# A change to a kernel

A Trainium2 kernel in raw Bass. Each change is traced through the code before it is run; then its result is given, and at the end why.

## The inputs

From the reference program:

~~~python
D_MODEL = 1024
BATCH = 1
SEQ = 256
DEPTH = 2
CHUNK = 64
Q_BLOCK = 128
ROPE_THETA = 500000.0
NORM_EPS = 1e-6
NEG_INF = -1e30
N_EVEN = (DEPTH + 1) // 2
N_ODD = DEPTH // 2
H_A = 8
Q_LORA = 256
KV_LORA = 128
NOPE_A = 64
ROPE_A = 32
V_A = 64
H_B = 8
DH_B = 64
ROT_B = DH_B // 4
H_IDX = 8
D_IDX = 32
ROT_IDX = D_IDX // 4
TOPK_MAX = 256
EVEN_SPLIT_SIZES = (Q_LORA, KV_LORA, ROPE_A, H_B * DH_B, H_B * DH_B, H_B * DH_B, H_IDX * D_IDX, D_IDX, H_IDX)
IN_EVEN = sum(EVEN_SPLIT_SIZES)
MIX_EVEN = H_A * V_A + H_B * DH_B
H_C = 8
DH_C = 64
ROT_C = DH_C // 4
IN_ODD = 3 * H_C * 2 * DH_C
MIX_ODD = H_C * 2 * DH_C
D_FF = 2816
N_EXP = 8
TOP_E = 2
D_FF_E = 3584
kernel_name = 'hybrid_mla_dsa_diffattn_moe_streaming'
_drawn_inputs = setup_inputs
def setup_inputs(seed: int = 0) -> dict:
    key = jax.random.key(seed)
    keys = jax.random.split(key, 32)
    kl = [keys[i] for i in range(32)]
    f32 = jnp.float32
    def w(i, shape, fan_in):
        return jax.random.normal(kl[i], shape, f32) * fan_in ** -0.5
    def gain(i, shape):
        return 1.0 + 0.02 * jax.random.normal(kl[i], shape, f32)
    E, O = N_EVEN, N_ODD
    return {
        'x': jax.random.normal(kl[0], (BATCH, SEQ, D_MODEL), f32),
        'ev_norm_mix': gain(1, (E, D_MODEL)),
        'ev_w_in': w(2, (E, D_MODEL, IN_EVEN), D_MODEL),
        'ev_g_q_lat': gain(3, (E, Q_LORA)),
        'ev_w_uq': w(4, (E, Q_LORA, H_A * (NOPE_A + ROPE_A)), Q_LORA),
        'ev_g_kv_lat': gain(5, (E, KV_LORA)),
        'ev_w_ukv': w(6, (E, KV_LORA, H_A * (NOPE_A + V_A)), KV_LORA),
        'ev_g_idx_k': gain(7, (E, D_IDX)),
        'ev_w_out': w(8, (E, MIX_EVEN, D_MODEL), MIX_EVEN),
        'ev_norm_ffn': gain(9, (E, D_MODEL)),
        'ev_w_gate': w(10, (E, D_MODEL, D_FF), D_MODEL),
        'ev_w_up': w(11, (E, D_MODEL, D_FF), D_MODEL),
        'ev_w_down': w(12, (E, D_FF, D_MODEL), D_FF),
        'od_norm_mix': gain(13, (O, D_MODEL)),
        'od_w_qkv': w(14, (O, D_MODEL, IN_ODD), D_MODEL),
        'od_lambda_q1': 0.1 * jax.random.normal(kl[15], (O, DH_C), f32),
        'od_lambda_k1': 0.1 * jax.random.normal(kl[16], (O, DH_C), f32),
        'od_lambda_q2': 0.1 * jax.random.normal(kl[17], (O, DH_C), f32),
        'od_lambda_k2': 0.1 * jax.random.normal(kl[18], (O, DH_C), f32),
        'od_g_sub': gain(19, (O, 2 * DH_C)),
        'od_w_out': w(20, (O, MIX_ODD, D_MODEL), MIX_ODD),
        'od_norm_ffn': gain(21, (O, D_MODEL)),
        'od_w_router': w(22, (O, D_MODEL, N_EXP), D_MODEL),
        'od_w_gate_e': w(23, (O, N_EXP, D_MODEL, D_FF_E), D_MODEL),
        'od_w_up_e': w(24, (O, N_EXP, D_MODEL, D_FF_E), D_MODEL),
        'od_w_down_e': w(25, (O, N_EXP, D_FF_E, D_MODEL), D_FF_E),
        'final_norm': gain(26, (D_MODEL,)),
    }
def setup_inputs(seed=0):
    import zlib
    import numpy as np
    out = dict(_drawn_inputs(seed))
    spreads = {}
    factors = {'ev_g_q_lat': 3.838,
     'od_norm_mix': 2.691,
     'final_norm': 22.131,
     'od_lambda_k1': 3.233,
     'od_lambda_k2': 5.143,
     'od_g_sub': 3.308,
     'od_norm_ffn': 3.071}
    for name, (base, spread) in spreads.items():
        noise = np.random.default_rng([zlib.crc32(name.encode()), seed]).standard_normal(out[name].shape)
        drawn = base * np.exp(spread * noise) if base else spread * noise
        out[name] = __import__('jax').numpy.asarray(drawn.astype(out[name].dtype))
    for name, factor in factors.items():
        out[name] = (out[name] * factor).astype(out[name].dtype)
    return out
~~~

## The kernel

This version passes the check below. Parts that the changes do not touch are left out, as marked.

~~~python
import math
from contextlib import ExitStack
import concourse.bass as bass
from concourse import mybir
ALU = mybir.AluOpType
ACT = mybir.ActivationFunctionType
AX = mybir.AxisListType
F32 = mybir.dt.float32
F32R = mybir.dt.float32r
I32 = mybir.dt.int32
U32 = mybir.dt.uint32
P = 128
S, D = 256, 1024
T = S // P
KC = D // P
EPS = 1e-6
# ... lines 17 to 19 left out
H = 8
NOPE, ROPE_A, V_A = 64, 32, 64
# ... lines 22 to 24 left out
D_FF, D_FF_E, N_EXP = 2816, 3584, 8
# ... lines 26 to 32 left out
RAW, HL = 7, 3
TW = 2048
# ... lines 35 to 40 left out
T_MOE = T_OUT1 + 4
AHEAD = 3
# ... lines 43 to 55 stand in the diff
def ffn_tiles(n):
# ... lines 57 to 66 left out
def job_tiles(n):
    if n == 0:
        return [0, 1], [2, 3], []
    b = 4 + 6 * (n - 1)
    if n < E_STEPS:
        return [b, b + 1], [b + 2, b + 3], [b + 4, b + 5]
    return [], [], [b, b + 1]
def trunk(nc, a):
    x_in, consts_in, rope_in, out = a["x"], a["consts"], a["rope"], a["out"]
    with ExitStack() as ctx:
        base = 16512
        limit = 229368
        def at(name, offset, shape, dt=F32):
            return nc.alloc_sbuf_tensor_at(name, shape, dt, offset=offset).ap()
        top = [base]
        def sb(name, shape, dt=F32):
            size = 4
            for n in shape[1:]:
                size *= n
            o = top[0]
            top[0] = (o + size + 31) // 32 * 32
            assert top[0] <= limit, (name, top[0])
            return at(name, o, shape, dt), o
        def sem(name):
            return ctx.enter_context(nc.semaphore(name))
        raw, _ = sb("raw", [P, RAW, TW])
        w_hi, _ = sb("w_hi", [P, HL, TW], F32R)
        w_lo, _ = sb("w_lo", [P, HL, TW], F32R)
        x, _ = sb("x_sb", [P, T, D])
        xt_hi, xt_at = sb("xt_hi", [P, KC, S], F32R)
        xt_lo, _ = sb("xt_lo", [P, KC, S], F32R)
        z, z_at = sb("z", [P, T, ZW])
        qa, qa_at = sb("qa", [P, T, H, NOPE + ROPE_A])
        ka, ka_at = sb("ka", [P, T, H, NOPE + ROPE_A])
        qk_t, qk_at = sb("qk_t", [P, 2, KC, S])
# ... lines 102 to 104 left out
        pt, _ = sb("pt", [P, 2, 2, P])
        cst, _ = sb("cst", [P, N_CONST])
        rope, _ = sb("rope_sb", [P, T, N_ROT])
        key_mask, _ = sb("key_mask", [P, T, S])
        gains, _ = sb("gains", [P, N_GAINS])
        stat, _ = sb("stat", [P, 96])
        sums, _ = sb("sums", [P, 64])
        peak, _ = sb("peak", [P, 4, 2])
# ... lines 113 to 120 stand in the diff
        lat_hi = at("lat_hi", qk_at, [P, 3, S], F32R)
        lat_lo = at("lat_lo", qk_at + 3072, [P, 3, S], F32R)
        qb_t = at("qb_t", xt_at + 4096, [P, 4, S])
        kb_t = at("kb_t", xt_at + 12288, [P, 4, S])
        ob_hi = at("ob_hi", qk_at, [P, 4, S], F32R)
# ... lines 126 to 138 left out
        xg_tok = at("xg_tok", xt_at + 8192, [P, D])
        zeros = at("zeros", qa_at, [P, D])
        gain_row = at("gain_row", idx_at, [P, D])
        y_hi = at("y_hi", qa_at, [P, D], F32R)
        y_lo = at("y_lo", qa_at + 4096, [P, D], F32R)
# ... lines 144 to 153 stand in the diff
        wr = at("wr", pr_at + 4096, [P, KC, N_EXP])
        wr_hi = at("wr_hi", pr_at + 4352, [P, KC, N_EXP], F32R)
        wr_lo = at("wr_lo", pr_at + 4608, [P, KC, N_EXP], F32R)
        final_gain = at("final_gain", pr_at, [P, D])
# ... lines 158 to 160 left out
        junk = at("junk", sc_at + 2048, [P, D])
        ident = cst[:, K_ID:K_ID + P]
        iota = cst[:, K_IOTA:K_IOTA + P]
        tri = cst[:, K_TRI:K_TRI + P]
        iota_e = cst[:, K_E:K_E + 8]
        ones, _ = sb("ones", [P, P])
        ones_r, _ = sb("ones_r", [P, P], F32R)
        tri_r, _ = sb("tri_r", [P, P], F32R)
        iota_1, _ = sb("iota_1", [P, P])
        chose_r, _ = sb("chose_r", [P, T, 8], F32R)
        hidden = [cst[:, K_HID:K_HID + P], cst[:, K_HID + P:K_HID + P + S]]
        B = [nc.alloc_psum_tensor(f"bank{i}", [P, 512], F32).ap() for i in range(8)]
# ... lines 173 to 179 left out
        tile_used = sem("tile_used")
# ... lines 181 to 183 left out
        squares = sem("squares")
        var_ready = sem("var_ready")
        root_ready = sem("root_ready")
# ... lines 187 to 190 left out
        inv_ready = sem("inv_ready")
# ... lines 192 to 194 left out
        o_t = sem("o_t")
        o_filled_hi = sem("o_filled_hi")
# ... lines 197 to 240 left out
        hi_gathered = sem("hi_gathered")
# ... lines 242 to 248 stand in the diff
        m_t = sem("m_t")
        m_thi = sem("m_thi")
        m_tlo = sem("m_tlo")
        sel_ready = sem("sel_ready")
# ... lines 253 to 255 left out
        sel_turned = sem("sel_turned")
        sel_t_ready = sem("sel_t_ready")
        y_hi_ready = sem("y_hi_ready")
        y_lo_ready = sem("y_lo_ready")
        scattered = sem("scattered")
        added = sem("added")
        late_landed = sem("late_landed")
        zeros_set = sem("zeros_set")
        rows_cleared = sem("rows_cleared")
        gain_row_landed = sem("gain_row_landed")
        rows_scaled = sem("rows_scaled")
# ... lines 267 to 273 stand in the diff
        w_in, w_out0, w_qkv, w_out1 = a["ev_w_in"][0], a["ev_w_out"][0], a["od_w_qkv"][0], a["od_w_out"][0]
# ... lines 275 to 318 left out
        def _(sp):
            sp.dma_start(x[:, :, :], x_in[0].rearrange("(b p) d -> p b d", p=P)).then_inc(x_landed, 16)
            for i, (chunks, width, src) in enumerate(PRE):
# ... lines 322 to 328 stand in the diff
                for n in range(E_STEPS + 1):
                    g, u, d = job_tiles(n)
                    srcs = [gate_w[:, 4 * k:4 * k + 4, 512 * n:512 * n + 512] for k in range(len(g))]
                    srcs += [up_w[:, 4 * k:4 * k + 4, 512 * n:512 * n + 512] for k in range(len(u))]
# ... lines 333 to 339 stand in the diff
                            s = (T_MOE + i) % RAW
                            sp.wait_ge(lo_ready, j * JOB + T_MOE + i - RAW + 1)
# ... lines 342 to 361 stand in the diff
        def _(act):
            act.dma_start(cst[:, :], consts_in).then_inc(cst_landed, 16)
            act.dma_start(gain_rows[G_MIX0:G_MIX0 + 8, :], a["ev_norm_mix"][0].rearrange("(c p) -> c p", p=P)).then_inc(mix_landed, 16)
            def hi_part(i, size=None):
                size = size_of[i] if size is None else size
                act.wait_ge(raw_landed[i % RAW], 16 * (i // RAW + 1))
                if i >= HL:
                    act.wait_ge(tile_used, i - HL + 1)
                act.activation(w_hi[:, i % HL, 0:size], raw[:, i % RAW, 0:size], ACT.Copy).then_inc(hi_ready, 1)
            def job_hi(j, i):
                g = T_MOE + i
                act.wait_ge(raw_landed[g % RAW], j * (16 * JOB // RAW) + 16 * (g // RAW + 1))
                act.wait_ge(tile_used, j * JOB + g - HL + 1)
                act.activation(w_hi[:, g % HL, :], raw[:, g % RAW, :], ACT.Copy).then_inc(hi_ready, 1)
            counts = {"squares": 0, "var": 0}
            def token_squares(col):
                for b in range(T):
                    if b:
                        act.wait_ge(squares, counts["squares"])
                    act.activation(junk, x[:, b], ACT.Square, scale=1.0 / 32, accum_out=stat[:, col + b:col + b + 1])\
                       .then_inc(squares, 1)
                    counts["squares"] += 1
            def root(c0, n):
                counts["var"] += 1
                act.wait_ge(var_ready, counts["var"])
                act.activation(stat[:, c0:c0 + n], stat[:, c0:c0 + n], ACT.Sqrt).then_inc(root_ready, 1)
# ... lines 388 to 675 left out
            for b in range(T):
                act.wait_ge(xn_split_lo, b + 1)
                act.activation(xn[:, b], xn[:, b], ACT.Copy, scale=stat[:, 6 + b:7 + b]).then_inc(rows_scaled, 1)
            act.wait_ge(chosen, 2)
            act.activation(moe_s[:, 32:34], moe_s[:, 32:34], ACT.Exp).then_inc(gate_exp, 1)
            def take_next(j):
                act.wait_ge(tile_used, j * JOB + T_MOE + job_tiles(E_STEPS - 1)[1][-1] + 1)
                for k in range(2):
# ... lines 684 to 694 stand in the diff
                        if i >= AHEAD:
                            job_hi(j, i)
                    if g:
                        act.wait_ge(tile_used, j * JOB + T_MOE + g[-1] + 1)
                        if n:
                            act.wait_ge(m_h, j * E_STEPS + n)
# ... lines 701 to 707 stand in the diff
                           .then_inc(m_thi, 1)
                    if n == E_STEPS:
                        job_hi(j, d[1])
# ... lines 711 to 729 stand in the diff
                    ("ev_norm_ffn", G_FFN0, 8), ("od_norm_mix", G_MIX1, 8), ("od_g_sub", G_SUB, 1),
# ... lines 731 to 734 left out
            pool.dma_start(g_idx, a["ev_g_idx_k"].to_broadcast([P, D_IDX])).then_inc(small_landed, 16)
            for k, name in enumerate(("od_lambda_q1", "od_lambda_k1", "od_lambda_q2", "od_lambda_k2")):
                pool.dma_start(lam_in[:, k], a[name].to_broadcast([P, DH])).then_inc(small_landed, 16)
            pool.memset(ones[:, :], 1.0).then_inc(ones_set, 1)
# ... lines 739 to 743 left out
            def rotate(qk, n):
# ... lines 745 to 755 left out
                pool.tensor_tensor(x1, x1, t2, ALU.subtract)
                pool.tensor_tensor(x2, x2, t1, ALU.add).then_inc(qk_roped, 1)
            rotate(z[:, :, Q_B:V_B].rearrange("p b (n d) -> p b n d", n=2 * H), 2 * H)
            pool.wait_ge(x_added, 1)
            pool.memset(zeros, 0.0).then_inc(zeros_set, 1)
# ... lines 761 to 766 stand in the diff
# ... lines 767 to 769 left out
            for n in range(2 * H):
# ... lines 771 to 773 left out
                pool.tensor_scalar(p_1, p_1, stat[:, COEF + n:COEF + n + 1], None, ALU.mult).then_inc(weighed, 1)
                pool.wait_ge(weighed, n + 1)
                pool.tensor_tensor(p_0, p_0, p_1, ALU.add).then_inc(mixed, 1)
# ... lines 777 to 782 left out
            pool.dma_start(final_gain[:, :], a["final_norm"].rearrange("(o d) -> o d", o=1).to_broadcast([P, D]))\
                .then_inc(late_landed, 16)
            pool.dma_start(gain_row, a["od_norm_ffn"].to_broadcast([P, D])).then_inc(gain_row_landed, 16)
            pool.wait_ge(rows_scaled, T)
            pool.wait_ge(rows_known, 1)
            pool.wait_ge(rows_cleared, 16 * COLS)
            for b in range(T):
# ... lines 790 to 795 stand in the diff
            def link(ins):
                steps[0] += 1
                ins.then_inc(v_step, 1)
                dve.wait_ge(v_step, steps[0])
            def lo_part(i):
                size = size_of[i]
                dve.wait_ge(hi_ready, i + 1)
                dve.tensor_tensor(w_lo[:, i % HL, 0:size], raw[:, i % RAW, 0:size], w_hi[:, i % HL, 0:size].bitcast(F32),
                                  ALU.subtract).then_inc(lo_ready, 1)
            def job_lo(j, i):
                g = T_MOE + i
                dve.wait_ge(hi_ready, j * JOB + g + 1)
                dve.tensor_tensor(w_lo[:, g % HL, :], raw[:, g % RAW, :], w_hi[:, g % HL, :].bitcast(F32), ALU.subtract)\
                   .then_inc(lo_ready, 1)
            counts = {"squares": 0, "root": 0, "chunks": 0, "inverse": 0}
            def inverse_root(c0, n, squared, scale=1.0):
                counts["squares"] += squared
                dve.wait_ge(squares, counts["squares"])
                dve.tensor_scalar(stat[:, c0:c0 + n], stat[:, c0:c0 + n], scale, EPS, ALU.mult, ALU.add).then_inc(var_ready, 1)
                counts["root"] += 1
                dve.wait_ge(root_ready, counts["root"])
                dve.reciprocal(stat[:, c0:c0 + n], stat[:, c0:c0 + n]).then_inc(inv_ready, 1)
                counts["inverse"] += 1
                dve.wait_ge(inv_ready, counts["inverse"])
# ... lines 820 to 1147 left out
            turn(18, 2, lambda g: turn_c(1, 0, g))
            head_norm(0, 2)
            turn(20, 2, lambda g: turn_c(1, 1, g))
            lo_part(T_OUT1)
            dve.wait_ge(rows_cleared, 16 * COLS)
            def beside_second(i):
                if i == 1:
                    qkv_unit(5)
                elif i == 2:
# ... lines 1157 to 1170 left out
            dve.tensor_scalar(iota_1, iota, 1.0, None, ALU.add).then_inc(iota_ready, 1)
            dve.wait_ge(wr_split, 4)
            dve.tensor_tensor(wr_lo[:, :, :], wr[:, :, :], wr_hi[:, :, :].bitcast(F32), ALU.subtract).then_inc(wr_split_lo, 1)
# ... lines 1174 to 1176 left out
            def gain_rows_of(b):
                dve.wait_ge(x_added, 6 + 2 * b)
                dve.tensor_tensor(xn[:, b], x[:, b], gain_row, ALU.mult).then_inc(rows_gained, 1)
            gain_rows_of(0)
            fill_block(0, lambda c: G_FFN1 + c)
# ... lines 1182 to 1193 stand in the diff
                    e = dve.tensor_tensor(xg_lo[:, 4 * k:4 * k + 4, :], B[1 + 2 * k].rearrange("p (c t) -> p c t", c=4),
                                          xg_hi[:, 4 * k:4 * k + 4, :].bitcast(F32), ALU.subtract)
                e.then_inc(xg_lo_ready, 1)
            def small(c, n=16):
                return moe_s[:, c:c + n]
# ... lines 1199 to 1208 stand in the diff
                link(dve.max(top[:, b], lg[:, b]))
                link(dve.max_index(top_i[:, b], top[:, b], lg[:, b]))
                link(dve.tensor_copy(pick[:, b], top_i[:, b, 0:2]))
                dve.tensor_scalar(pick_0[:, b], iota_e, pick[:, b, 0:1], None, ALU.is_equal)
                link(dve.tensor_scalar(tmp[:, b], iota_e, pick[:, b, 1:2], None, ALU.is_equal))
                dve.tensor_tensor(chose_r[:, b], pick_0[:, b], tmp[:, b], ALU.add).then_inc(chosen, 1)
# ... lines 1215 to 1220 left out
            chose = chose_r[:, :, :].bitcast(F32)
# ... lines 1222 to 1225 left out
            for b in range(T):
                one = dve.tensor_scalar(sel[:, b, :], iota_1, spot[:, b, 0:1], None, ALU.is_equal)
            one.then_inc(sel_ready, 1)
            for b in range(T):
                dve.wait_ge(xn_split, b + 1)
# ... lines 1231 to 1294 stand in the diff
                    if d:
                        dve.wait_ge(m_thi, j * E_STEPS + n)
# ... lines 1297 to 1342 stand in the diff
                pe.matmul(out_ap, l_hi, r_hi, start=first, stop=False)
                pe.matmul(out_ap, l_hi, r_lo, start=False, stop=False)
                return pe.matmul(out_ap, l_lo, r_hi, start=False, stop=last)
# ... lines 1346 to 1798 left out
            def gather_first(part, half):
# ... lines 1800 to 1803 left out
                m.then_inc(hi_gathered if part is xn_hi else gathered, 1)
            def turn_next(j):
                pe.wait_ge(x_rows_landed, j * 16 + 16)
                for half in range(2):
# ... lines 1808 to 1815 stand in the diff
            pe.wait_ge(sel_ready, 1)
# ... lines 1817 to 1819 left out
# ... lines 1820 to 1828 stand in the diff
                        pe.wait_ge(hi_ready, j * JOB + g + 1)
# ... lines 1830 to 1832 left out
                        pe.wait_ge(lo_ready, j * JOB + g + 1)
# ... lines 1834 to 1836 left out
                        m.then_inc(tile_used, 1)
                def turn_h(n):
# ... lines 1839 to 1846 stand in the diff
                pe.wait_ge(xg_lo_ready, j + 1)
                for n in range(E_STEPS + 1):
                    g, u, d = job_tiles(n)
                    if g:
# ... lines 1851 to 1858 stand in the diff
                        if n:
                            pe.wait_ge(m_h, j * E_STEPS + n)
# ... lines 1861 to 1866 stand in the diff
# ... lines 1867 to 1869 left out
                            pe.wait_ge(lo_ready, j * JOB + k + 1)
                            for c in range(4):
                                m = with_lo(B[5 + half][:, :], ht_hi[:, c, turned(n - 1)], lo_of(k, c, 512), n == E_STEPS and c == 3)
# ... lines 1873 to 1892 stand in the diff
# ... lines 1893 to 1919 left out
    return c, np.concatenate(r, axis=1).astype(np.float32)
# ... lines 1921 to 1936 left out
~~~

## The check

Each version is built for the chip and then run in the instruction-level simulator with its race detector on. The run must end, and the outputs must be finite and agree with the reference within bounds. A version can fail by a data race, a semaphore race, a deadlock, NaN or inf, wrong values, a read of memory that it has not written, or a refusal by the build. The simulator fills memory that was never written with NaN and refuses most reads of bytes that still belong to an earlier tile. The race detector takes semaphore waits and drains, with what follows from them, as order. Queue order serves between TensorE's matmuls and transposes, except in the row-tile case below; on another engine it does not order a compute instruction's write after an earlier compute instruction's read, whatever the distance. It also counts as data races, when nothing orders them, two engines on one PSUM bank and 32-partition quadrant, reads included; two matmuls from different row tiles of one tiling mode into one bank and quadrant; and two Pool instructions in which different Q7 cores both read or both write the same 16 partitions, the cores being counted from each operand's start partition. A wait on an engine's compute instruction covers its earlier compute instructions. Most reads of SBUF or PSUM bytes last written under another tensor's name are refused, padding included.

## Change 1, to the kernel above

~~~diff
--- before.py
+++ after.py
@@ -43,13 +43,15 @@
 E_STEPS = D_FF_E // 512
 JOB = 6 * E_STEPS
 MAX_OVER = 3
-COLS = N_EXP + MAX_OVER + 1
-SLOTS = COLS * P
+COLS = N_EXP + MAX_OVER
+SLOTS = (COLS + 1) * P
+EMPTY = COLS * P
+LAST = N_EXP - 1
 FILL_FFN, FILL_QKV, FILL_MOE = 8, 24, 40
 QKV_COLS = [0, 1024, 2048, 512, 1536, 2560]
 NEXT_X = 20
 assert JOB % RAW == 0 and JOB % HL == 0
-COEF, RECIP_1, HEAD_MS, LAM, NEG_LAM = 16, 32, 64, 80, 84
+COEF, RECIP_1, HEAD_MS, LAM, NEG_LAM, LAST_MS = 16, 32, 64, 80, 84, 88
 G_MIX0, G_QL, G_KV, G_FFN0, G_MIX1, G_SUB, G_FFN1, N_GAINS = 0, 8, 10, 11, 19, 27, 28, 36
 K_ID, K_IOTA, K_TRI, K_HID, K_E, N_CONST = 0, 128, 256, 384, 768, 776
 R_16, R_8, R_4, N_ROT = 0, 32, 48, 56
@@ -113,8 +115,9 @@
         recip, _ = sb("recip", [P, 8])
         top8, _ = sb("top8", [P, 8])
         over, _ = sb("over", [P, 5], I32)
-        rows, _ = sb("rows", [P, 2 * T], U32)
+        rows, _ = sb("rows", [P, 4 * T], U32)
         x_rows = nc.dram_tensor("x_rows", [SLOTS, D], F32, kind="Internal").ap()
+        y_rows = nc.dram_tensor("y_rows", [SLOTS, D], F32, kind="Internal").ap()
         xn = at("xn", z_at + 16384, [P, T, D])
         sg = at("sg", z_at, [P, T, 512])
         hh = at("hh", z_at + 4096, [P, T, 512])
@@ -144,10 +147,9 @@
         sel = at("sel", qa_at + 8192, [P, T, P], F32R)
         sel_t = at("sel_t", qa_at + 9216, [P, S], F32R)
         ident_r = at("ident_r", qa_at + 10240, [P, P], F32R)
-        place = at("place", qa_at + 10752, [P, T, COLS])
-        gate = at("gate", qa_at + 10752 + 96, [P, T, COLS])
-        place_now = at("place_now", qa_at + 10944, [P, T])
-        gate_now = at("gate_now", qa_at + 10976, [P, T])
+        y = at("y", qa_at, [P, D])
+        y_got = at("y_got", qk_at, [P, 2 * T, D])
+        gained = at("gained", xt_at + 8192, [P, 512])
         moe_s = at("moe_s", pr_at + 4928, [P, 240])
         top_i = at("top_i", pr_at + 4864, [P, T, 8], U32)
         over_s = at("over_s", sc_at + 1024, [P, 144])
@@ -242,7 +244,11 @@
         rows_gained = sem("rows_gained")
         gate_exp = sem("gate_exp")
         places = sem("places")
-        place_copied = sem("place_copied")
+        y_out = sem("y_out")
+        y_stored = sem("y_stored")
+        y_rows_known = sem("y_rows_known")
+        y_got_landed = sem("y_got_landed")
+        rows_all_stored = sem("rows_all_stored")
         routed = sem("routed")
         m_silu = sem("m_silu")
         m_h = sem("m_h")
@@ -267,7 +273,9 @@
         rows_known = sem("rows_known")
         rows_sent = sem("rows_sent")
         x_rows_landed = sem("x_rows_landed")
+        half_gained = sem("half_gained")
         done = sem("done")
+        done_1 = sem("done_1")
         stored = sem("stored")
         def col_tile(w, half, c0, width):
             return w.rearrange("(c p) f -> p c f", p=P)[:, 4 * half:4 * half + 4, c0:c0 + width]
@@ -322,7 +330,7 @@
                 if i >= RAW:
                     sp.wait_ge(lo_ready, i - RAW + 1)
                 sp.dma_start(slot(raw, i % RAW, chunks, width), src).then_inc(raw_landed[i % RAW], 16)
-            def load(j, e, wanted):
+            def load(j, e, wanted, last=False):
                 gate_w = a["od_w_gate_e"][0, bass.ds(e, 1)].rearrange("o (c p) f -> p (o c) f", p=P)
                 up_w = a["od_w_up_e"][0, bass.ds(e, 1)].rearrange("o (c p) f -> p (o c) f", p=P)
                 down_w = a["od_w_down_e"][0, bass.ds(e, 1)].rearrange("o (c p) f -> p (o c) f", p=P)
@@ -333,7 +341,7 @@
                     srcs += [down_w[:, 4 * n - 4:4 * n, 512 * k:512 * k + 512] for k in range(len(d))]
                     for i, src in zip(g + u + d, srcs):
                         if i in wanted:
-                            if i == NEXT_X:
+                            if i == NEXT_X and not last:
                                 sp.wait_ge(rows_sent, 16 * 2 * T)
                                 sp.wait_ge(gathered, j * 2 + 2)
                                 sp.dma_start(xg_tok, x_rows[bass.ds((j + 1) * P, P)]).then_inc(x_rows_landed, 16)
@@ -342,20 +350,20 @@
                             sp.dma_start(slot(raw, s, 4, 512), src).then_inc(raw_landed[s], 16)
             head, rest = range(2), range(2, JOB)
             load(0, 0, head)
-            with sp.Fori(0, N_EXP - 1) as j:
+            with sp.Fori(0, LAST - 1) as j:
                 load(j, j, rest)
                 load(j + 1, j + 1, head)
-            load(N_EXP - 1, N_EXP - 1, rest)
-            sp.wait_ge(routed, 1)
+            load(LAST - 1, LAST - 1, rest)
+            sp.wait_ge(routed, 2)
             n_over = sp.value_load(over[0:1, 0:1], min_val=0, max_val=MAX_OVER)
-            load(N_EXP, sp.value_load(over[0:1, 1:2], min_val=0, max_val=N_EXP - 1), head)
+            load(LAST, sp.value_load(over[0:1, 1:2], min_val=0, max_val=N_EXP - 1), head)
             with sp.If(n_over > 0):
                 with sp.Fori(0, n_over) as i:
-                    load(i + N_EXP, sp.value_load(over[0:1, bass.ds(i + 1, 1)], min_val=0, max_val=N_EXP - 1), rest)
-                    load(i + (N_EXP + 1), sp.value_load(over[0:1, bass.ds(i + 2, 1)], min_val=0, max_val=N_EXP - 1), head)
-            load(n_over + N_EXP, 0, range(2, AHEAD))
+                    load(i + LAST, sp.value_load(over[0:1, bass.ds(i + 1, 1)], min_val=0, max_val=N_EXP - 1), rest)
+                    load(i + N_EXP, sp.value_load(over[0:1, bass.ds(i + 2, 1)], min_val=0, max_val=N_EXP - 1), head)
+            load(n_over + LAST, LAST, rest, last=True)
             for b in range(T):
-                sp.wait_ge(done, b + 1)
+                sp.wait_ge(done if b == 0 else done_1, 2 - b)
                 sp.dma_start(out[0].rearrange("(b p) d -> b p d", p=P)[b], x[:, b]).then_inc(stored, 16)
             sp.wait_ge(stored, 16 * T)
         @block.scalar
@@ -684,11 +692,7 @@
                     act.wait_ge(gathered, j * 2 + 2 + k + 1)
                     act.activation(xg_hi[:, 4 * k:4 * k + 4, :], B[1 + 2 * k].rearrange("p (c t) -> p c t", c=4), ACT.Copy)\
                        .then_inc(xg_hi_ready, 1)
-            def take_turned(j):
-                act.wait_ge(sel_turned, j + 1)
-                act.activation(sel_t[:, :], B[7][:, 0:S], ACT.Copy).then_inc(sel_t_ready, 1)
-            take_turned(0)
-            def job(j):
+            def job(j, last=False):
                 for n in range(E_STEPS + 1):
                     g, u, d = job_tiles(n)
                     for i in g + u:
@@ -701,7 +705,8 @@
                         act.activation(sg[:, 0], B[0][:, :], ACT.Silu).then_inc(m_silu, 1)
                     if n == E_STEPS:
                         job_hi(j, d[0])
-                        take_next(j)
+                        if not last:
+                            take_next(j)
                     if d:
                         act.wait_ge(m_t, j * E_STEPS + n)
                         act.activation(ht_hi[:, :, turned(n - 1)], B[4].rearrange("p (c t) -> p c t", c=4), ACT.Copy)\
@@ -711,19 +716,44 @@
                     elif d:
                         for i in d:
                             job_hi(j, i)
+                    if last and n == 1:
+                        act.wait_ge(y_stored, j * 16 + 16)
+                        act.activation(stat[:, 92:93], ones[:, 0:1], ACT.Copy).then_inc(rows_all_stored, 1)
+                    if last and n == 4:
+                        act.wait_ge(sel_turned, 1)
+                        act.activation(sel_t[:, :], B[7][:, 0:S], ACT.Copy).then_inc(sel_t_ready, 1)
+            def leave(j):
+                act.wait_ge(y_stored, j * 16 + 16)
                 for i in range(AHEAD):
                     if i:
                         act.wait_ge(tile_used, j * JOB + T_MOE + JOB - 2 + i)
-                        act.activation(y_hi[:, 512 * (i - 1):512 * i], B[4 + i][:, :], ACT.Copy).then_inc(y_hi_ready, 1)
+                        act.activation(y[:, 512 * (i - 1):512 * i], B[4 + i][:, :], ACT.Copy).then_inc(y_out, 1)
                     job_hi(j + 1, i)
-                take_turned(j + 1)
+                act.wait_ge(y_out, j * 2 + 4)
+                act.dma_start(y_rows[bass.ds(j * P, P)], y).then_inc(y_stored, 16)
             act.wait_ge(routed, 1)
             n_over = act.value_load(over[0:1, 0:1], min_val=0, max_val=MAX_OVER)
-            with act.Fori(0, n_over + N_EXP) as j:
+            with act.Fori(0, n_over + LAST) as j:
                 job(j)
-            act.wait_ge(added, n_over * 4 + 4 * N_EXP + 1)
-            token_squares(14)
-            root(14, 2)
+                leave(j)
+            end = n_over + LAST
+            job(end, last=True)
+            act.activation(stat[:, 93:94], ones[:, 0:1], ACT.Sqrt)
+            for k in range(2):
+                act.wait_ge(tile_used, end * JOB + T_MOE + JOB - 1 + k)
+                act.activation(y_hi[:, 512 * k:512 * k + 512], B[5 + k][:, :], ACT.Copy).then_inc(y_hi_ready, 1)
+            for k in range(4):
+                b, half = k % 2, k // 2
+                act.wait_ge(added, k + 1)
+                if half:
+                    act.wait_ge(squares, counts["squares"] - 1)
+                act.activation(junk[:, 512 * b:512 * b + 512], x[:, b, 512 * half:512 * half + 512], ACT.Square, scale=1.0 / 32,
+                               accum_out=stat[:, LAST_MS + k:LAST_MS + k + 1]).then_inc(squares, 1)
+                counts["squares"] += 1
+            root(LAST_MS, 2)
+            act.wait_ge(inv_ready, 9)
+            act.wait_ge(half_gained, 1)
+            act.activation(x[:, 0, 0:512], gained, ACT.Copy, scale=stat[:, LAST_MS:LAST_MS + 1]).then_inc(done, 1)
         @block.gpsimd
         def _(pool):
             gain_names = [("ev_g_q_lat", G_QL, 2), ("ev_g_kv_lat", G_KV, 1),
@@ -761,6 +791,7 @@
             pool.wait_ge(zeros_set, 1)
             for k in range(COLS):
                 pool.dma_start(x_rows[k * P:k * P + P], zeros).then_inc(rows_cleared, 16)
+            pool.dma_start(y_rows[EMPTY:EMPTY + 1], zeros[0:1]).then_inc(y_stored, 16)
             def rotate_unit(k):
                 c0 = QKV_COLS[k]
                 pool.wait_ge(unit_out[11 + k], 2)
@@ -790,6 +821,11 @@
                 for k in range(2):
                     pool.indirect_dma_start(x_rows, bass.IndirectOffsetOnAxis(ap=rows[:, 2 * b + k:2 * b + k + 1], axis=0), xn[:, b], None)\
                         .then_inc(rows_sent, 16)
+            pool.wait_ge(y_rows_known, 1)
+            pool.wait_ge(rows_all_stored, 1)
+            for k in range(2 * T):
+                pool.indirect_dma_start(y_got[:, k], None, y_rows, bass.IndirectOffsetOnAxis(ap=rows[:, 2 * T + k:2 * T + k + 1], axis=0))\
+                    .then_inc(y_got_landed, 16)
         @block.vector
         def _(dve):
             steps = [0]
@@ -1182,12 +1218,6 @@
             add_out(1, 1)
             gain_rows_of(1)
             fill_block(1, lambda c: G_FFN1 + c)
-            def select(j):
-                dve.tensor_copy(place_now[:, :], place[:, :, bass.ds(j, 1)].rearrange("p b o -> p (b o)")).then_inc(place_copied, 1)
-                dve.wait_ge(place_copied, j)
-                for b in range(T):
-                    e = dve.tensor_scalar(sel[:, b, :], iota, place_now[:, b:b + 1], None, ALU.is_equal)
-                e.then_inc(sel_ready, 1)
             def take_next(j):
                 for k in range(2):
                     dve.wait_ge(xg_hi_ready, j * 2 + 2 + k + 1)
@@ -1199,10 +1229,9 @@
             def pair(c):
                 return small(c).rearrange("p (b e) -> p b e", b=T)
             lg, top, gap, pick = pair(0), pair(16), small(32, 2), small(40, 4).rearrange("p (b k) -> p b k", b=T)
-            chose, mix, tmp, spot, pick_0 = pair(48), pair(64), pair(80), pair(96), pair(184)
-            cnt, ov, cum, rank, number = (small(c, 8) for c in (112, 120, 128, 136, 168))
+            tmp, spot, pick_0 = pair(80), pair(96), pair(184)
+            ov, cum, rank, number, last_at = (small(c, 8) for c in (120, 128, 136, 168, 176))
             this, over_e = (over_s[:, c:c + 24].rearrange("p (o e) -> p o e", o=MAX_OVER) for c in (0, 24))
-            over_place, over_gate = (over_s[:, c:c + 48].rearrange("p (b o e) -> p b o e", b=T, o=MAX_OVER) for c in (48, 96))
             def two_best(b):
                 dve.wait_ge(logits, b + 1)
                 link(dve.tensor_copy(lg[:, b], B[b][:, 0:8]))
@@ -1231,64 +1260,77 @@
                 dve.scalar_tensor_tensor(xn_lo[:, b], xn[:, b], stat[:, 6 + b:7 + b], xn_hi[:, b].bitcast(F32),
                                          ALU.mult, ALU.subtract).then_inc(xn_split_lo, 1)
             dve.wait_ge(counted, 1)
-            link(dve.tensor_copy(cnt, B[5][:, 0:8]))
+            link(dve.tensor_scalar(ov, B[5][:, 0:8], float(P), None, ALU.is_gt))
+            link(dve.tensor_tensor_scan(cum, ones[:, 0:8], ov, 0.0, ALU.mult, ALU.add))
+            dve.tensor_copy(over[:, 0:1], cum[:, 7:8]).then_inc(routed, 1)
             for b in range(T):
                 link(dve.scalar_tensor_tensor(spot[:, b], B[6 + b][:, 0:8], 1.0, chose[:, b], ALU.add, ALU.mult))
-            link(dve.tensor_scalar(ov, cnt, float(P), None, ALU.is_gt))
-            link(dve.tensor_tensor_scan(cum, ones[:, 0:8], ov, 0.0, ALU.mult, ALU.add))
-            link(dve.tensor_tensor(rank, cum, ov, ALU.mult))
-            link(dve.memset(number, 0.0))
-            dve.tensor_copy(number[:, 0:1], cum[:, 7:8])
-            for o in range(MAX_OVER):
-                one = dve.tensor_scalar(this[:, o], rank, float(o + 1), None, ALU.is_equal)
-            link(one)
-            link(dve.tensor_tensor(over_e, this, iota_e.unsqueeze(1).to_broadcast([P, MAX_OVER, 8]), ALU.mult))
-            link(dve.tensor_reduce(number[:, 1:1 + MAX_OVER], over_e, AX.X, ALU.add))
-            dve.tensor_copy(over[:, :], number[:, 0:5]).then_inc(routed, 1)
+            dve.wait_ge(routed, 1)
+            n_over = dve.value_load(over[0:1, 0:1], min_val=0, max_val=MAX_OVER)
             for k in range(2):
                 dve.wait_ge(gathered, k + 1)
                 one = dve.tensor_copy(xg_lo[:, 4 * k:4 * k + 4, :], B[2 * k].rearrange("p (c t) -> p c t", c=4))
             one.then_inc(xg_lo_ready, 1)
             job_lo(0, 2)
-            link(dve.memset(place[:, :, :], -1.0))
-            link(dve.memset(gate[:, :, :], 0.0))
-            link(dve.tensor_scalar(place[:, :, 0:8], spot, -1.0, None, ALU.add))
-            dve.wait_ge(gate_exp, 1)
-            link(dve.tensor_scalar(small(34, 2), gap, 1.0, None, ALU.add))
-            link(dve.reciprocal(small(36, 2), small(34, 2)))
-            for b in range(T):
-                link(dve.scalar_tensor_tensor(mix[:, b], tmp[:, b], moe_s[:, 32 + b:33 + b], pick_0[:, b], ALU.mult, ALU.add))
-                link(dve.tensor_scalar(mix[:, b], mix[:, b], moe_s[:, 36 + b:37 + b], None, ALU.mult))
-            dve.tensor_copy(gate[:, :, 0:8], mix)
-            for b in range(T):
-                dve.tensor_tensor(over_place[:, b], this, spot[:, b].unsqueeze(1).to_broadcast([P, MAX_OVER, 8]), ALU.mult)
-                one = dve.tensor_tensor(over_gate[:, b], this, mix[:, b].unsqueeze(1).to_broadcast([P, MAX_OVER, 8]), ALU.mult)
+            link(dve.tensor_tensor(rank, cum, ov, ALU.mult))
+            for o in range(MAX_OVER):
+                one = dve.tensor_scalar(this[:, o], rank, float(o + 1), None, ALU.is_equal)
             link(one)
-            dve.tensor_reduce(place[:, :, N_EXP:N_EXP + MAX_OVER], over_place, AX.X, ALU.add)
-            link(dve.tensor_reduce(gate[:, :, N_EXP:N_EXP + MAX_OVER], over_gate, AX.X, ALU.add))
-            link(dve.tensor_scalar(place[:, :, N_EXP:N_EXP + MAX_OVER], place[:, :, N_EXP:N_EXP + MAX_OVER], -1.0 - P, None, ALU.add))
+            link(dve.tensor_tensor(over_e, this, iota_e.unsqueeze(1).to_broadcast([P, MAX_OVER, 8]), ALU.mult))
+            dve.memset(number[:, MAX_OVER:MAX_OVER + 1], 0.0)
+            dve.tensor_reduce(number[:, 0:MAX_OVER], over_e, AX.X, ALU.add)
+            link(dve.tensor_scalar(last_at[:, 0:MAX_OVER + 1], iota[:, 0:MAX_OVER + 1], cum[:, 7:8], float(LAST), ALU.is_equal, ALU.mult))
+            dve.tensor_tensor(over[:, 1:MAX_OVER + 2], number[:, 0:MAX_OVER + 1], last_at[:, 0:MAX_OVER + 1], ALU.add).then_inc(routed, 1)
             first_row, moved = small(144, 8), small(152, 8)
             row_of, moved_of = pair(200), over_s[:, 0:16].rearrange("p (b e) -> p b e", b=T)
             row_at = small(216, 2 * T)
-            dve.tensor_scalar(first_row, iota_e, float(P), -1.0, ALU.mult, ALU.add)
-            link(dve.tensor_tensor(moved, rank, iota_e, ALU.subtract))
-            link(dve.tensor_scalar(moved, moved, float(P), float((N_EXP - 2) * P), ALU.mult, ALU.add))
+            link(dve.tensor_scalar(first_row, iota_e, float(P), -1.0, ALU.mult, ALU.add))
+            link(dve.scalar_tensor_tensor(first_row[:, LAST:N_EXP], cum[:, 7:8], float(P), first_row[:, LAST:N_EXP], ALU.mult, ALU.add))
+            link(dve.scalar_tensor_tensor(moved, rank, float(P), first_row, ALU.mult, ALU.subtract))
             for b in range(T):
-                dve.scalar_tensor_tensor(moved_of[:, b], spot[:, b], float(P), moved, ALU.is_gt, ALU.mult)
-                link(dve.tensor_tensor(row_of[:, b], spot[:, b], first_row, ALU.add))
+                dve.tensor_tensor(row_of[:, b], spot[:, b], first_row, ALU.add)
+            link(dve.tensor_scalar(moved, moved, float((N_EXP - 3) * P - 1), None, ALU.add))
+            for b in range(T):
+                one = dve.scalar_tensor_tensor(moved_of[:, b], spot[:, b], float(P), moved, ALU.is_gt, ALU.mult)
+            link(one)
             link(dve.tensor_tensor(row_of, row_of, moved_of, ALU.add))
-            for b in range(T):
-                for k, one in enumerate((pick_0, tmp)):
-                    link(dve.tensor_tensor_reduce(moved_of[:, b], one[:, b], row_of[:, b], 1.0, 0.0, ALU.mult, ALU.add,
-                                                  row_at[:, 2 * b + k:2 * b + k + 1]))
-            dve.tensor_copy(rows[:, :], row_at).then_inc(rows_known, 1)
-            dve.wait_ge(routed, 1)
-            dve.engine_nop().then_inc(added, 1)
-            def job(j):
+            def pick_rows():
+                for b in range(T):
+                    for k, one in enumerate((pick_0, tmp)):
+                        link(dve.tensor_tensor_reduce(moved_of[:, b], one[:, b], row_of[:, b], 1.0, 0.0, ALU.mult, ALU.add,
+                                                      row_at[:, 2 * b + k:2 * b + k + 1]))
+            pick_rows()
+            dve.tensor_copy(rows[:, 0:2 * T], row_at).then_inc(rows_known, 1)
+            def rows_to_add():
+                spot_7, row_7 = spot[:, :, LAST], row_of[:, :, LAST]
+                absent = small(112, 2)
+                link(dve.tensor_scalar(absent, row_7, -1.0, float(EMPTY), ALU.mult, ALU.add))
+                link(dve.scalar_tensor_tensor(absent, spot_7, float(P), absent, ALU.is_le, ALU.mult))
+                link(dve.tensor_tensor(row_7, row_7, absent, ALU.add))
+                pick_rows()
+                dve.tensor_copy(rows[:, 2 * T:4 * T], row_at).then_inc(y_rows_known, 1)
+            gate_0, gate_1, gate_7, part_7 = (small(c, 2) for c in (36, 38, 44, 46))
+            def gates():
+                dve.wait_ge(gate_exp, 1)
+                link(dve.tensor_scalar(small(34, 2), gap, 1.0, None, ALU.add))
+                link(dve.reciprocal(gate_0, small(34, 2)))
+                link(dve.tensor_tensor(gate_1, gate_0, gap, ALU.mult))
+                dve.tensor_tensor(gate_7, gate_0, pick_0[:, :, LAST], ALU.mult)
+                link(dve.tensor_tensor(part_7, gate_1, tmp[:, :, LAST], ALU.mult))
+                link(dve.tensor_tensor(gate_7, gate_7, part_7, ALU.add))
+            def select_last():
+                for b in range(T):
+                    one = dve.tensor_scalar(sel[:, b, :], iota_1, spot[:, b, LAST:N_EXP], None, ALU.is_equal)
+                one.then_inc(sel_ready, 1)
+            def add_rows(b, k):
+                dve.wait_ge(y_got_landed, 16 * 2 * T)
+                link(dve.scalar_tensor_tensor(x[:, b], y_got[:, 2 * b + k], small(36 + 2 * k + b, 1), x[:, b], ALU.mult, ALU.add))
+            def job(j, last=False):
+                early = job_tiles(1)[0][0]
                 for n in range(E_STEPS + 1):
                     g, u, d = job_tiles(n)
                     for i in g + u:
-                        if i >= AHEAD:
+                        if i >= AHEAD and i != early:
                             job_lo(j, i)
                     if n == E_STEPS:
                         job_lo(j, d[0])
@@ -1297,46 +1339,63 @@
                         dve.tensor_tensor(ht_lo[:, :, turned(n - 1)], B[4].rearrange("p (c t) -> p c t", c=4),
                                           ht_hi[:, :, turned(n - 1)].bitcast(F32), ALU.subtract).then_inc(m_tlo, 1)
                     if n == E_STEPS:
-                        take_next(j)
+                        if not last:
+                            take_next(j)
                         job_lo(j, d[1])
                     elif d:
                         for i in d:
                             job_lo(j, i)
+                    if n == 0:
+                        job_lo(j, early)
                     if g:
                         dve.wait_ge(tile_used, j * JOB + T_MOE + u[-1] + 1)
                         dve.wait_ge(m_silu, j * E_STEPS + n + 1)
                         if n:
                             dve.wait_ge(m_t, j * E_STEPS + n)
                         dve.tensor_tensor(hh[:, 0], sg[:, 0], B[2][:, :], ALU.mult).then_inc(m_h, 1)
-                    if n == 3:
-                        dve.wait_ge(sel_turned, j + 1)
-                        dve.tensor_copy(gate_now[:, :], gate[:, :, bass.ds(j, 1)].rearrange("p b o -> p (b o)"))
-                        select(j + 1)
-                for k in range(2):
-                    dve.wait_ge(y_hi_ready, j * 2 + k + 1)
-                    dve.tensor_tensor(y_lo[:, 512 * k:512 * k + 512], B[5 + k][:, :],
-                                      y_hi[:, 512 * k:512 * k + 512].bitcast(F32), ALU.subtract).then_inc(y_lo_ready, 1)
-                    if k == 0:
-                        job_lo(j + 1, 0)
-                for k in range(4):
-                    b, half = k % 2, k // 2
-                    part = x[:, b, 512 * half:512 * half + 512]
-                    dve.wait_ge(scattered, j * 4 + k + 1)
-                    if k == 0:
-                        dve.wait_ge(added, j * 4 + 1)
-                    dve.scalar_tensor_tensor(part, B[SCATTER_BANKS[k]][:, :], gate_now[:, b:b + 1], part, ALU.mult, ALU.add)\
-                       .then_inc(added, 1)
-                    if k == 0:
-                        job_lo(j + 1, 1)
-                job_lo(j + 1, 2)
-            n_over = dve.value_load(over[0:1, 0:1], min_val=0, max_val=MAX_OVER)
-            with dve.Fori(0, n_over + N_EXP) as j:
+                    if last:
+                        if n == 0:
+                            rows_to_add()
+                        elif n == 1:
+                            select_last()
+                        elif n == 2:
+                            gates()
+                        elif n < 7:
+                            add_rows(*divmod(n - 3, 2))
+            dve.engine_nop().then_inc(y_out, 2)
+            with dve.Fori(0, n_over + LAST) as j:
                 job(j)
-            inverse_root(14, 2, 2)
+                for i in range(AHEAD):
+                    job_lo(j + 1, i)
+            job(n_over + LAST, last=True)
             dve.wait_ge(late_landed, 32)
-            for b in range(T):
-                dve.scalar_tensor_tensor(x[:, b], x[:, b], stat[:, 14 + b:15 + b], final_gain[:, :], ALU.mult, ALU.mult)\
-                   .then_inc(done, 1)
+            def add_scattered(k):
+                b, half = k % 2, k // 2
+                part = x[:, b, 512 * half:512 * half + 512]
+                dve.wait_ge(scattered, k + 1)
+                dve.scalar_tensor_tensor(part, B[SCATTER_BANKS[k]][:, :], gate_7[:, b:b + 1], part, ALU.mult, ALU.add).then_inc(added, 1)
+            for k in range(2):
+                dve.wait_ge(y_hi_ready, k + 1)
+                dve.tensor_tensor(y_lo[:, 512 * k:512 * k + 512], B[5 + k][:, :],
+                                  y_hi[:, 512 * k:512 * k + 512].bitcast(F32), ALU.subtract).then_inc(y_lo_ready, 1)
+                if k == 0:
+                    add_scattered(0)
+            for k in range(1, 4):
+                add_scattered(k)
+            dve.wait_ge(added, 4)
+            dve.tensor_tensor(gained, x[:, 0, 0:512], final_gain[:, 0:512], ALU.mult).then_inc(half_gained, 1)
+            counts["squares"] += 4
+            dve.wait_ge(squares, counts["squares"])
+            mean = stat[:, LAST_MS:LAST_MS + 2]
+            dve.scalar_tensor_tensor(mean, mean, EPS, stat[:, LAST_MS + 2:LAST_MS + 4], ALU.add, ALU.add).then_inc(var_ready, 1)
+            counts["root"] += 1
+            dve.wait_ge(root_ready, counts["root"])
+            dve.reciprocal(mean, mean).then_inc(inv_ready, 1)
+            counts["inverse"] += 1
+            dve.wait_ge(inv_ready, counts["inverse"])
+            dve.scalar_tensor_tensor(x[:, 0, 512:], x[:, 0, 512:], stat[:, LAST_MS:LAST_MS + 1], final_gain[:, 512:], ALU.mult, ALU.mult)\
+               .then_inc(done, 1)
+            dve.scalar_tensor_tensor(x[:, 1], x[:, 1], stat[:, LAST_MS + 1:LAST_MS + 2], final_gain, ALU.mult, ALU.mult).then_inc(done_1, 1)
         @block.tensor
         def _(pe):
             def three(out_ap, l_hi, l_lo, r_hi, r_lo, first, last):
@@ -1808,8 +1867,8 @@
                     for c in range(4 * half, 4 * half + 4):
                         m = pe.transpose(B[1 + 2 * half][:, (c % 4) * P:(c % 4 + 1) * P], xg_tok[:, c * P:c * P + P], ident)
                     m.then_inc(gathered, 1)
-            def turn_sel(j):
-                pe.wait_ge(sel_ready, j + 1)
+            def turn_sel():
+                pe.wait_ge(sel_ready, 2)
                 for b in range(T):
                     m = pe.matmul(B[7][:, b * P:b * P + P], sel[:, b, :], ident_r[:, :], start=True, stop=True)
                 m.then_inc(sel_turned, 1)
@@ -1820,9 +1879,7 @@
             pe.wait_ge(xn_split_lo, 2)
             for half in range(2):
                 gather_first(xn_lo, half)
-            pe.wait_ge(routed, 1)
-            turn_sel(0)
-            def job(j):
+            def job(j, last=False):
                 def products(tiles, bank):
                     for k, i in enumerate(tiles):
                         g = T_MOE + i
@@ -1839,8 +1896,6 @@
                     pe.wait_ge(m_h, j * E_STEPS + n + 1)
                     if n:
                         pe.wait_ge(m_tlo, j * E_STEPS + n)
-                    else:
-                        pe.wait_ge(added, j * 4 + 1)
                     for c in range(4):
                         m = pe.transpose(B[4][:, c * P:c * P + P], hh[:, 0, c * P:c * P + P], ident)
                     m.then_inc(m_t, 1)
@@ -1851,8 +1906,10 @@
                         if n:
                             pe.wait_ge(m_silu, j * E_STEPS + n)
                         products(g, 0)
-                    if n == 5:
+                    if n == 5 and not last:
                         turn_next(j)
+                    if n == 3 and last:
+                        turn_sel()
                     if d and n < E_STEPS:
                         turn_h(n - 1)
                     if u:
@@ -1861,6 +1918,8 @@
                         products(u, 2)
                     if d:
                         pe.wait_ge(m_tlo, j * E_STEPS + n)
+                        if n == 1:
+                            pe.wait_ge(y_out, j * 2 + 2)
                         for half, i in enumerate(d):
                             k = T_MOE + i
                             pe.wait_ge(hi_ready, j * JOB + k + 1)
@@ -1873,20 +1932,20 @@
                             m.then_inc(tile_used, 1)
                             if n == E_STEPS - 1 and half == 0:
                                 turn_h(n)
-                pe.wait_ge(sel_t_ready, j + 1)
-                for k in range(4):
-                    b, half = k % 2, k // 2
-                    pe.wait_ge(y_lo_ready, j * 2 + half + 1)
-                    for part in (y_hi, y_lo):
-                        m = pe.matmul(B[SCATTER_BANKS[k]][:, :], sel_t[:, b * P:b * P + P], part[:, 512 * half:512 * half + 512],
-                                      start=(part is y_hi), stop=(part is y_lo))
-                    m.then_inc(scattered, 1)
-                pe.wait_ge(added, j * 4 + 2)
-                turn_sel(j + 1)
             pe.wait_ge(xg_hi_ready, 2)
+            pe.wait_ge(routed, 1)
             n_over = pe.value_load(over[0:1, 0:1], min_val=0, max_val=MAX_OVER)
-            with pe.Fori(0, n_over + N_EXP) as j:
+            with pe.Fori(0, n_over + LAST) as j:
                 job(j)
+            job(n_over + LAST, last=True)
+            pe.wait_ge(sel_t_ready, 1)
+            for k in range(4):
+                b, half = k % 2, k // 2
+                pe.wait_ge(y_lo_ready, half + 1)
+                for part in (y_hi, y_lo):
+                    m = pe.matmul(B[SCATTER_BANKS[k]][:, :], sel_t[:, b * P:b * P + P], part[:, 512 * half:512 * half + 512],
+                                  start=(part is y_hi), stop=(part is y_lo))
+                m.then_inc(scattered, 1)
     return nc
 SCATTER_BANKS = [7, 4, 5, 6]
 def turn_bank(g):
~~~

### Trace

1. Hunks in order.
 - Constants: `COLS` 12 to 11, `SLOTS` stays 1536, `EMPTY`=1408, `LAST`=7, `LAST_MS`=88.
 - Tensors: `rows` 16 to 32 bytes; DRAM `y_rows`; `place`/`gate` views go; `y` (qa_at), `y_got` (qk_at, 16384 bytes), `gained` (xt_at+8192) come.
 - Semaphores: `place_copied` goes; `y_out`, `y_stored`, `y_rows_known`, `y_got_landed`, `rows_all_stored`, `half_gained`, `done_1` come.
 - SP: jobs 0..6, then overflow jobs, then expert 7 last; stores wait `done`/`done_1`.
 - ScalarE: `leave(j)` stores y by DMA; last job turns sel, then a split norm.
 - Pool: zero row at EMPTY, four gathers.
 - VectorE: new routing arithmetic, early tile 4, `rows_to_add`, `select_last`, `gates`, `add_rows`, final norm.
 - PE: `turn_sel` once at n=3, scatter once, `y_out` wait at n=1.

2. Row arithmetic. `first_row[e]` = 128e-1; for e=7, `cum[:,7:8]`*128 is added, so expert 7 sits in block 7+n_over, the last job. Overflow rank r should land in job 6+r at slot spot-129: row (6+r)*128+spot-129. Code: `moved` = 128r - first_row + 5*128-1, added to spot+first_row, gives 128r+639+spot. The target is 768+128r+spot-129 = 128r+639+spot. Equal. Largest block is 10; cleared blocks are 0..10 because COLS=11. It closes.

3. `over` table. `last_at[o]` is 7 where o equals n_over; `number[0:3]` holds overflow experts, `number[3]`=0. With n_over=0, over[1]=7 and `load(LAST, over[1], head)` loads expert 7. With n_over=3, trip i=2 reads over[3] and over[4]=7. Inside five columns. SP waits `routed` 2 before reading columns 1..4; the others wait 1 and read column 0, a separate write. At most three experts can exceed 128 out of 512 picks. The unlinked `memset` and `tensor_reduce` of `number` are covered by the `link` on `last_at`.

4. Weight stream. Tiles 0,1 of job j+1 come from `head`, tile 2 from `rest`; the final `load(n_over + LAST, LAST, rest, last=True)` supplies 2..41. `NEXT_X` is skipped only there, matching the missing `turn_next` and both missing `take_next`. `xg_lo_ready` reaches 1+end, and PE wants end+1. Equal.

5. Does tile 4 taken early by VectorE deadlock? `job_lo(j,4)` at n=0 wants `hi_ready` for tile 4. ScalarE reaches it at n=1 after Silu of n=0, which wants tile 1 used; tile 4 itself wants tile 1 used. Neither wants m_h of n=0. PE's tiles 0,1 need lo 0,1, done before. The n=1 loop skips 4, so `lo_ready` order stays 3,4,5. No cycle.

6. `y_out`. The nop gives 2. PE at j=0, n=1 wants 2; ScalarE's increments in `leave(0)` need `tile_used` beyond that PE wait, so they cannot meet it early. `leave(0)` wants 4 = 2+2 before the DMA. PE at j=1 wants 4, so B5 and B6 are read before they are rewritten. Last job end: PE wants 2*end+2, exactly all. Is an increment of 2 legal? The Trainium skill's overview says compute semaphores step by 1, with no account of what a builder does with 2 on `engine_nop()`. This stays a small refusal risk.

7. `y_stored`. Pool's zero row gives 16; `leave(0)` waits 16, `leave(1)` 32, last job n=1 waits 16*end+16. ScalarE's DMA is issued after each wait, so no mixing of partial counts, the hazard that the Trainium skill's DMA page describes. `y` shares bytes with `zeros`: the x_rows clears were awaited by VectorE through `rows_cleared` 16*COLS, which reaches ScalarE via `routed`. `y_hi` later rewrites those bytes after all stores are awaited.

8. Removed waits. PE lost `added` before transposing into B4; B4 is no longer scattered per job. At n=0 `m_h` comes from VectorE after its previous B4 read, and VectorE waited `m_thi` for ScalarE's. sg of n=6: ScalarE at n=7 waited `m_t`, which follows `m_h`. hh likewise through `m_thi`. B0 and B2 follow `m_h` too. In job 0, B6/B7 spot reads precede the nop. All close.

9. Last job cross-engine order. VectorE n=0 `rows_to_add` gives `y_rows_known`; ScalarE n=1 gives `rows_all_stored`; Pool gathers; VectorE n=3 waits 64. ScalarE n=1 needs nothing of VectorE n=3. `select_last` (VectorE n=1) raises `sel_ready` to 2, PE turns at n=3, ScalarE copies at n=4. No cycle. sel's old readers finished before VectorE's `gathered` 2. sel_t is 9216..10240, clear of y_lo ending 8192.

10. Gathered rows. For expert 7 with spot at most 128, `absent` = EMPTY-row, so the row becomes 1408, zeroed. With spot above 128 the row stays in the overflow block, stored by `leave`. All other blocks 0..end-1 are stored whole, so no unwritten row is read. `row_at` is rewritten after links that cover the earlier copy to `rows`. The y_got bytes: the aliases in the left-out lines cannot all be seen; whether ht_hi lies there is undecidable from the print.

11. Gates. gate_0 = 1/(1+e), gate_1 = gate_0*e at 38, `small(36 + 2*k + b)` picks them; columns 44..47 are clear of `pick` (40..43). gate_7 combines both choices of expert 7; overflow tokens meet a zero selection row. Correct. add_rows pairs (0,0),(0,1),(1,0),(1,1) at n=3..6, each linked.

12. Scatter. PE k=0 writes B7 after `sel_t_ready`; k=1 writes B4 after y_lo_ready 1; k=2,3 write B5, B6 after y_lo_ready 2, which follows VectorE's reads and, by y_hi_ready, ScalarE's. VectorE's `add_scattered(0)` between the two y_lo needs only half 0. No deadlock and no bank conflict.

13. Final norm. Squares k=0..3 fill 88..91; k=2 reuses junk[0:512] after waiting the count past k=0; k=3 past k=1. VectorE adds 4 to its count, sums 88+90 and 89+91 with EPS; scale 1/32 squared is 1/1024. `gained` waits `added` 4; ScalarE overwrites x[:,0,0:512] after `half_gained`. Its scale waits `inv_ready` 9: the earlier inverse calls are left out, so whether 9 is the last count cannot be checked. A smaller true total would hang, a larger one would race. `done` 2 needs both writers; `done_1` needs 1. The xg_tok bytes under `gained` were last read by PE before `gathered`, long past.

14. Other new operands: `ones` reaches ScalarE via VectorE's scan and `routed`; stat columns 88..93 lie within 96. `rows` grows inside its 32-byte rounding.

15. No printed line gives a failure. The riskiest new access is ScalarE's read of stat[88] behind the literal 9, with the gather into `y_got` next; the gather's DRAM source is closed by `act.wait_ge(y_stored, j * 16 + 16)`, while the literal rests on unseen lines. The forecast is a pass, with those residual risks.

Verdict before the run: it passes the check (chance of passing: 77 in 100).

### Result

The version failed with a data race.

~~~text
RaceCondition: Single-core race (core 0)
WRITE(oc_hi_84) without proper synchronization with prior op READ(zeros_96) that updates y_stored to 16, but this WRITE only waited on y_stored >= 0. The prior op is SDMA packets on SWDGE queue 0 (qPoolDynamic) engines 0,1,2,3,4,5,6,7,8,9,10,11,12,13,14,15 (#23 on engine 0).
Prior Instruction I-2689 :  PL DMACopy out=[dt.float32@y_rows_set+1441792:[[64, 16], [1, 1], [1, 64]]] in=[dt.float32@zeros_96_set:[[1024, 1], [64, 16], [1, 64]]] queue=qPoolDynamic mode=Copy oob_is_err=True cce_op=AluOpType.bypass single_packet=False ant_dge_precooked=False  update:S[y_stored]+=16
Current Instruction I-1894 : ACT Activation wait:S[o_t]>=5 out=[dt.float32r@oc_hi_84_set:[[1024, 128], [256, 4], [1, 128]]] in=[dt.float32@bank1_set:[[512, 128], [1, 512]], 0, dt.float32@gains_66_set+27:[[36, 128], [1, 1]], 0] func=ActivationFunctionType.Copy  update:S[o_filled_hi]++1
~~~

## Trying a fix

The message pairs ScalarE's write of `oc_hi` (I-1894, waiting `o_t` >= 5) with the read of `zeros` by Pool's DMA I-2689, which raises `y_stored` to 16; the write is ordered only after `y_stored` >= 0. Destination offset 1441792 = 1408*1024 identifies the added zero-row store to `y_rows[EMPTY:EMPTY + 1]`. The eleven `x_rows` clears raise `rows_cleared`, awaited by VectorE at 16*COLS after `lo_part(T_OUT1)`; that wait likely reaches `oc_hi` through left-out lines. The twelfth reader raises another semaphore, first awaited by `leave(0)`, far later. A repair can await its 16 before those bytes are reused. VectorE's existing `rows_cleared` wait is the place, since the same path then carries both, and `y_stored` keeps its later counts. No other printed added DMA reads `zeros`.

~~~diff
--- before.py
+++ after.py
@@ -1187,4 +1187,5 @@
             lo_part(T_OUT1)
             dve.wait_ge(rows_cleared, 16 * COLS)
+            dve.wait_ge(y_stored, 16)
             def beside_second(i):
                 if i == 1:
~~~

The new wait covers the zero-row read wherever the old one covers the clears. Pool issues that store straight after them, so no cycle arises. The next increment of `y_stored` comes from `leave(0)`, after its own wait for the same 16, hence no semaphore race. Risks are that `oc_hi` is ordered after the clears by another route in left-out lines, or that a later fault was hidden, such as an alias of `y_got` or the literal 9. Chance of passing: 77 in 100.

The patched version stopped with an error in the simulator.

~~~text
RuntimeError: Attempt to update semaphore #197 y_stored but it's being used by a software dma
~~~

### A second try, on top of the first

The race report is gone and an error it had hidden shows: the first cause held, but that patch kept `y_stored` on a DMA that cannot share it. The simulator refuses an update of semaphore #197 `y_stored`, "being used by a software dma". The change gives one semaphore two kinds of producer: Pool's zero-row store, a software DMA, and `act.dma_start(y_rows[bass.ds(j * P, P)], y)` in `leave`, issued from ScalarE and hence hardware-generated. A repair can separate them. `rows_cleared` is raised only by Pool's clears in print, so the zero row can be its twelfth increment; both printed waits on it, VectorE's and Pool's, then need 16*COLS + 16. `y_stored` counts only ScalarE's stores, so its two waits drop their first 16. No other printed semaphore of the change mixes the two kinds.

~~~diff
--- before.py
+++ after.py
@@ -718,5 +718,5 @@
                             job_hi(j, i)
                     if last and n == 1:
-                        act.wait_ge(y_stored, j * 16 + 16)
+                        act.wait_ge(y_stored, j * 16)
                         act.activation(stat[:, 92:93], ones[:, 0:1], ACT.Copy).then_inc(rows_all_stored, 1)
                     if last and n == 4:
@@ -724,5 +724,5 @@
                         act.activation(sel_t[:, :], B[7][:, 0:S], ACT.Copy).then_inc(sel_t_ready, 1)
             def leave(j):
-                act.wait_ge(y_stored, j * 16 + 16)
+                act.wait_ge(y_stored, j * 16)
                 for i in range(AHEAD):
                     if i:
@@ -792,5 +792,5 @@
             for k in range(COLS):
                 pool.dma_start(x_rows[k * P:k * P + P], zeros).then_inc(rows_cleared, 16)
-            pool.dma_start(y_rows[EMPTY:EMPTY + 1], zeros[0:1]).then_inc(y_stored, 16)
+            pool.dma_start(y_rows[EMPTY:EMPTY + 1], zeros[0:1]).then_inc(rows_cleared, 16)
             def rotate_unit(k):
                 c0 = QKV_COLS[k]
@@ -817,5 +817,5 @@
             pool.wait_ge(rows_scaled, T)
             pool.wait_ge(rows_known, 1)
-            pool.wait_ge(rows_cleared, 16 * COLS)
+            pool.wait_ge(rows_cleared, 16 * COLS + 16)
             for b in range(T):
                 for k in range(2):
@@ -1186,6 +1186,5 @@
             turn(20, 2, lambda g: turn_c(1, 1, g))
             lo_part(T_OUT1)
-            dve.wait_ge(rows_cleared, 16 * COLS)
-            dve.wait_ge(y_stored, 16)
+            dve.wait_ge(rows_cleared, 16 * COLS + 16)
             def beside_second(i):
                 if i == 1:
~~~

`rows_cleared` totals twelve increments, 192, which both printed waits now demand. Pool's wait also puts the zero row before its gathers. `y_stored` stands at 16*j when `leave(j)` starts and at 16*end in the last job, so every store is still awaited before `y` is rewritten or gathered. The wait for 0 at j=0 is trivial. An unseen `rows_cleared` wait, an alias of `y_got` or the literal 9 could still fail. Chance of passing: 80 in 100.

The patched version passed the check.

The pass confirms both causes: all reads of `zeros` are now awaited, and each of the two semaphores is raised by one kind of DMA. It bears out the guess in the first try that VectorE's wait reaches `oc_hi` through left-out lines, without showing the route. The patch cures the fault and gives up no part of the change; VectorE waits for twelve DMAs, as before it. The patched version was not run on a chip.

## Why change 1 failed

The deciding rule is on the Trainium skill's DMA page: only the full 16 means that all of a DMA's data has landed, and nothing orders DMAs across the engines. Before the change `COLS` was 12, every DMA that read `zeros` counted on `rows_cleared`, and VectorE's wait for `16 * COLS` covered them all.

The chip is equally unprotected: a late read would put attention values in row `EMPTY`, which `add_rows` adds with a gate. How often that happens is not run.

The second fault has a rule of its own, which the second run shows: a semaphore that a software DMA uses may not also be updated by a DMA issued from ScalarE. `leave` would have met it even with the read ordered. What a chip does with such a shared semaphore is not run.

The trace in hindsight. Step 7 went wrong. It saw that "`y` shares bytes with `zeros`" and closed with "the x_rows clears were awaited by VectorE through `rows_cleared` 16*COLS". After the change that count is 176, which leaves out the zero row named at the start of the same step. The step checked the semaphore's arithmetic and `y`, `y_hi`, but not reuse of `qa_at` before the expert loop. It also added Pool's 16 and ScalarE's stores into one count without asking whether the two kinds of DMA may share a semaphore.

The printed code gave the hint. Pool waits for the clears itself before scattering, so VectorE's separate early wait most likely serves the bytes of `zeros`. Its reach via `routed` is also too late: the overwrite comes earlier.

Step 10 then took row 1408 as "zeroed", which this race leaves unproved. Step 15 said that no printed line gives a failure, though the two kinds of DMA that raise `y_stored` are both printed, and it ranked other accesses as the riskiest. For the race, the printed counts only show that the zero row's read is left out of the early wait; the write of `oc_hi` stands in left-out lines. The refusal risk in step 6 did not come about: `dve.engine_nop().then_inc(y_out, 2)` stands in the patched version, which passed, and so does the literal 9 of step 13.

To carry over. When a DMA that reads a scratch buffer is moved or added under a different completion semaphore, recount every reader of that buffer against the wait that frees its bytes. A wait that seems redundant for the DMA's destination may be guarding the source. Check too which kind of DMA already raises the semaphore: a software DMA and a hardware one need one each.
